# A change to a kernel

A Trainium2 kernel in Tile. Each change is traced through the code before it is run; then its result is given, and at the end why.

## The inputs

From the reference program:

~~~python
D_MODEL = 1024
BATCH = 1
SEQ = 256
DEPTH = 1
CTX_LEN = 256
GRID_W = 64
EPS = 1e-6
ATT_HEADS = 8
ATT_KV_HEADS = 2
ATT_GROUP = ATT_HEADS // ATT_KV_HEADS
HEAD_DIM = 128
ROPE_PAIRS_PER_AXIS = HEAD_DIM // 4
ROPE_THETA = 10000.0
Q_BLOCK = 128
GLA_HEADS = 4
GLA_DK = 64
GLA_DV = 128
GLA_RANK = 16
GLA_TAU = 16.0
GLA_CHUNK = 64
HY_WIDTH = 512
HY_ORDER = 2
HY_BANDS = 16
HY_EMB = 1 + 2 * HY_BANDS
HY_FFN = 64
HY_DECAY_SLOW = -math.log(1e-2) / 1.5
HY_DECAY_FAST = -math.log(1e-2) / 0.3
N_EXPERTS = 16
N_GROUPS = 4
EXPERTS_PER_GROUP = N_EXPERTS // N_GROUPS
TOP_K = 2
D_EXPERT = 512
N_BRANCH = 3
ATT_Q_W = ATT_HEADS * HEAD_DIM
ATT_KV_W = ATT_KV_HEADS * HEAD_DIM
GLA_K_W = GLA_HEADS * GLA_DK
GLA_V_W = GLA_HEADS * GLA_DV
KV_SPLITS = (ATT_KV_W, ATT_KV_W, GLA_K_W, GLA_V_W, 2 * GLA_RANK)
REST_SPLITS = (ATT_Q_W, GLA_K_W, GLA_V_W, 3 * HY_WIDTH, N_BRANCH * D_MODEL)
N_KV_COLS = sum(KV_SPLITS)
N_IN = N_KV_COLS + sum(REST_SPLITS)
DEPTH_2 = 2
PLE_DIM = 256
def setup_inputs(seed=0):
    out = dict(first_inputs(seed))
    for name, value in second_inputs(seed + 1).items():
        if name != "x":
            out[name + "_2"] = value
    return out
def setup_inputs(seed=0):
    import zlib
    import numpy as np
    out = dict(_drawn_inputs(seed))
    spreads = {}
    factors = {'q_norm_g': 8.0,
     'k_norm_g': 8.0,
     'gla_ba': 8.0,
     'gla_norm_g': 5.134,
     'hy_conv_b': 4.454,
     'hy_pos_b1': 8.0,
     'hy_sin_freq': 8.0,
     'hy_pos_b2': 5.719,
     'hy_decay': 2.85,
     'ab_q_norm_2': 8.0,
     'ab_kv_norm_2': 8.0,
     'c_subln_2': 8.0,
     'ffn_conv_b_2': 8.0}
    for name, (base, spread) in spreads.items():
        noise = np.random.default_rng([zlib.crc32(name.encode()), seed]).standard_normal(out[name].shape)
        drawn = base * np.exp(spread * noise) if base else spread * noise
        out[name] = jnp.asarray(drawn.astype(out[name].dtype))
    for name, factor in factors.items():
        out[name] = (out[name] * factor).astype(out[name].dtype)
    return out
~~~

## The kernel

This version passes the check below. Parts that the changes do not touch are left out, as marked.

~~~python
import math
from contextlib import ExitStack
import numpy as np
import concourse.bass as bass
import concourse.tile as tile
from concourse import mybir
F32 = mybir.dt.float32
F32R = mybir.dt.float32r
I32 = mybir.dt.int32
AF = mybir.ActivationFunctionType
OP = mybir.AluOpType
AX = mybir.AxisListType.X
PSUM = bass.MemoryType.PSUM
N = 256
D = 1024
# ... lines 16 to 29 left out
def shape_constants():
# ... lines 31 to 33 left out
    same = (s // 64) == (t // 64)
# ... lines 35 to 49 left out
    one["slots"] = np.tile(np.arange(64)[None, :] / 16, (128, 2))
# ... lines 51 to 86 left out
    lnc = np.where(cnt > 0, np.log(np.maximum(cnt, 1)), -1e30).reshape(2, 128, 256)
    one["lnc"] = lnc.transpose(1, 0, 2).reshape(128, 512)
    cols, groups, at, n = {}, {}, [], 0
    for g, names in CGROUPS.items():
        start = n
        for k in names.split():
            v = np.asarray(one[k], dtype=f32)
            cols[k] = (g, slice(n - start, n - start + v.shape[1]))
            at.append(v)
            n += v.shape[1]
        groups[g] = slice(start, n)
# ... lines 98 to 106 left out
def lay_out(I):
# ... lines 108 to 113 left out
    ak = w_in[:, 0:256].reshape(D, 2, 128)[:, :, eo].reshape(D, 256)
    aq = w_in[:, 1312:2336].reshape(D, 8, 128)[:, :, eo].reshape(D, 1024)
# ... lines 116 to 127 left out
    wg, wu, wd = (I["moe_w_" + k][0] for k in ("gate", "up", "down"))
    out["moe_gu"] = np.concatenate([pack(np.concatenate([wg[e], wu[e]], 1), 2, 1024) for e in range(N_EXP)], 0)
    out["moe_down"] = np.concatenate([pack(wd[e], 2, 1024) for e in range(N_EXP)], 0)
    ab = I["ab_w_in_2"][0]
    out["ab_a"] = pack(ab[:, :1536], 4, 512)
    out["ab_c"] = pack(ab[:, 1536:], 4, 336)
    out["ab_q"] = pack(I["ab_w_q_up_2"][0], 3, 384)
    out["ab_kv"] = pack(I["ab_w_kv_up_2"][0], 2, 1024)
    out["ab_out"] = pack(I["ab_w_out_2"][0], 4, 512)
    out["c_qkv"] = pack(I["c_w_qkv_2"][0], 4, 512)
    out["c_out"] = pack(I["c_w_out_2"][0], 4, 512)
    for i in range(2):
# ... lines 140 to 143 left out
        out[f"ple_proj{i}"] = pack(I["ple_w_proj_2"][i], 2, 1024)
# ... lines 145 to 153 left out
    for i in range(2):
        par[f"fconv_w{i}"] = np.stack([feat(I["ffn_conv_w_2"][i, j]) for j in range(3)], 1).reshape(128, 66)
        par[f"fconv_b{i}"] = feat(I["ffn_conv_b_2"][i])
        for k in ("ln_mix", "ln_ffn"):
# ... lines 158 to 174 left out
    for i in range(2):
        for k in ("ln_mix", "ln_ffn"):
# ... lines 177 to 179 left out
for _i in range(2):
    PAR += [(f"fconv_w{_i}", 66), (f"fconv_b{_i}", 22)]
    for _k in ("ln_mix", "ln_ffn"):
# ... lines 183 to 185 left out
def offsets(spec):
    out, n = {}, 0
    for k, w in spec:
        out[k] = slice(n, n + w)
        n += w
    return out, n
PCOLS, NPAR = offsets(PAR)
ROWS = {"row_a": offsets(ROW_A), "row_b": offsets(ROW_B)}
def stream_order():
    o = []
# ... lines 196 to 203 stand in the diff
    add("w_aq", 0, 4, 4, 512)
    add("w_gkq", 0, 2, 4, 512)
    add("w_gv", 0, 2, 4, 512)
    add("w_ga", 0, 1, 8, 32, "")
    m2 = 0
    for b in range(3):
# ... lines 210 to 221 left out
                add("w_br_gla" if b == 1 else "w_br_hy", j, j + 1, 4, 512, "c")
                add("mod2", m2, m2 + 2, 1, 2048, None)
                m2 += 2
    halves("w_out")
    for e in range(N_EXP + 1):
        if e < N_EXP:
# ... lines 228 to 245 stand in the diff
            if j in range(1, 10):
                add(f"ffn_down{i}", j - 1, j, 2, 1024)
        add(f"ffn_down{i}", 9, 11, 2, 1024)
        add(f"ple_gate{i}", 0, 4, 4, 512)
    return o
BUFS = {"u8": 19, "u4": 8, "u2": 6, "u1": 3, "uh": 4, "us": 7}
# ... lines 252 to 255 left out
class Side:
    def __init__(self):
        self.jobs = []
    def add(self, gen):
        self.jobs.append(gen)
        return gen
    def tick(self, n=1):
        for _ in range(n):
            for g in list(self.jobs):
                if next(g, self) is self:
                    self.jobs.remove(g)
    def finish(self, g):
        while g in self.jobs:
            self.tick()
def program(ctx, tc, A, out, dump=None):
    nc = tc.nc
    dump = dump or (lambda *a: None)
    ctx.enter_context(tc.manual_schedule())
    sb = ctx.enter_context(tc.tile_pool(name="sb", bufs=1))
    pp = ctx.enter_context(tc.tile_pool(name="pp", bufs=8, space=PSUM))
    V, S, G, P = nc.vector, nc.scalar, nc.gpsimd, nc.tensor
    uid = [0]
    def T(shape, name, dt=F32, tag=None):
        n = 4
        for s in shape[1:]:
            n *= s
        if tag is None:
            for t, lim in (("us", 128), ("uh", 512), ("u1", 1024), ("u2", 2048), ("u4", 4096), ("u8", 8192)):
                if n <= lim:
                    tag = t
                    break
        uid[0] += 1
        t = sb.tile(list(shape), dt, tag=tag, bufs=BUFS.get(tag, 1), name=f"{name}{uid[0]}")
        return t
    def T2(shape, name):
        n = 4 * math.prod(shape[1:])
        if n > 4096:
            return T(shape, name + "H", F32R), T(shape, name + "L", F32R)
        t = T([shape[0], 2, *shape[1:]], name, F32R)
        return t[:, 0], t[:, 1]
    def PS(name="ps"):
        uid[0] += 1
        t = pp.tile([128, 512], F32, tag="ps", bufs=8, name=f"{name}{uid[0]}")
        return t
    def mm3(ps, aH, aL, bH, bL, start, stop):
        P.matmul(ps, aH, bH, start=start, stop=False)
        P.matmul(ps, aH, bL, start=False, stop=False)
        P.matmul(ps, aL, bH, start=False, stop=stop)
    def split(h, l, src):
        S.activation(h, src, AF.Copy)
        V.tensor_tensor(l, src, h, op=OP.subtract)
    def bcast(ap, cols):
        return bass.AP(tensor=ap.tensor, offset=ap.offset, ap=[[0, 128], [1, cols]])
    def rsqrt(v, n, tag="us"):
        y = T([128, n], "rs", tag=tag)
# ... lines 311 to 319 left out
    raws, halves = {}, {}
    pos = {"raw": 0, "split": 0, "take": 0}
    def load(depth=None):
        at = order[pieces[min(pos["take"], len(pieces) - 1)][0]][0]
        while pos["raw"] < len(order) and len(raws) < (depth or RAW.get(at, RAW[None])):
# ... lines 325 to 327 left out
            nc.sync.dma_start(t.rearrange("p k c -> p (k c)"), A[name][b])
            raws[i] = t
            pos["raw"] += 1
    def stream():
        load()
        here = pieces[pos["take"]][0]
        while pos["split"] < len(pieces) and len(halves) <= AHEAD.get(order[here][0], AHEAD[None]):
            i, u = pieces[pos["split"]]
# ... lines 336 to 338 left out
            if cut is not None:
# ... lines 340 to 347 left out
                halves[i, u] = T2(list(w.shape), "w")
                split(*halves[i, u], w)
                if u == n - 1:
                    raws.pop(i)
                    load()
            pos["split"] += 1
    def take(name, b, u=0):
        i, v = pieces[pos["take"]]
        assert order[i][:2] == (name, b) and u == v, (order[i], v, name, b, u)
        stream()
        pos["take"] += 1
        return halves.pop((i, u)) if order[i][4] is not None else raws.pop(i)
    side = Side()
    def lin_tok(name, first, nk, xs, mts, cols, evac, tick=0, sub=None, cut=2, hold=0, ready=None):
        ps = {m: PS() for m in mts}
        at, n, kept = 0, nk * cut, []
        def go(m, w, at, last):
            c = sub.get(m, cols) if sub else cols
            kt = w[0].shape[1]
            for k in range(kt):
                h, l = xs(at + k, m)
                mm3(ps[m][:, :c], h, l, w[0][:, k, :c], w[1][:, k, :c], at + k == 0, last and k == kt - 1)
            if last:
                evac(m, ps[m])
        for i in range(n):
            w = take(name, first + i // cut, i % cut)
            if i == 0 and ready:
                ready(mts[0])
            for m in mts[:1] if i < hold else mts:
                go(m, w, at, i == n - 1)
            if i < hold:
                kept.append((w, at))
            at += w[0].shape[1]
            if i == min(hold, n) - 1:
                for m in mts[1:]:
                    if ready:
                        ready(m)
                    for w, a in kept:
                        go(m, w, a, i == n - 1 and a == kept[-1][1])
                kept = []
            if i % cut == cut - 1:
                side.tick(tick)
    def lin_feat(wh, wl, j, x, ps):
        kt = wh.shape[1]
        c = slice(j * 128, j * 128 + 128)
        for k in range(kt):
            h, l = x(k)
            mm3(ps, wh[:, k, c], wl[:, k, c], h, l, k == 0, k == kt - 1)
    def feat_block(name, b, x, per=1):
        for u in range(2):
            wh, wl = take(name, b, u)
            for j in range(per):
                g = u * per + j
                if g % 2 == 0:
                    ps = PS()
                lin_feat(wh, wl, j, x, ps[:, (g % 2) * 256:(g % 2) * 256 + 256])
                if g % 2:
                    yield ps
# ... lines 406 to 433 left out
    ident = C("ident")
# ... lines 435 to 438 left out
    st = {}
# ... lines 440 to 444 left out
        V.tensor_scalar(k, k, magic, None, op0=OP.subtract)
# ... lines 446 to 450 left out
    def hy_filters():
# ... lines 452 to 497 left out
        ab = []
# ... lines 499 to 601 left out
    def by_k(pair):
        return lambda k: (pair[0][:, k], pair[1][:, k])
    def xs_of(pair):
        def f(k, m):
            c = slice(m * 128, m * 128 + 128)
            return pair[0][:, k, c], pair[1][:, k, c]
        return f
# ... lines 609 to 615 left out
    def soft_rows(ps, n, scale, bias_scale):
        mx = T([128, 1], "mx")
        V.tensor_reduce(mx, ps, axis=AX, op=OP.max)
# ... lines 619 to 622 left out
        S.activation(e, ps, AF.Exp, bias=nb, scale=scale, accum_out=sm)
        rs = T([128, 1], "rsum")
        V.reciprocal(rs, sm)
        return e, rs
    def attention():
# ... lines 628 to 660 left out
        vH, vL = T2([128, 4, 256], "v")
# ... lines 662 to 677 left out
        qT = []
# ... lines 679 to 689 left out
        probs, pts = {}, {}
        def scores(u):
# ... lines 692 to 697 left out
            e, rs = soft_rows(ps, 512, sc, sc)
            V.tensor_scalar(e, e, rs, None, op0=OP.mult)
            probs[u] = e
        def turn(u):
# ... lines 702 to 708 left out
            pH, pL = pts[h]
            split(pH[:, :, m], pL[:, :, m], ps.rearrange("p (k t) -> p k t", k=4))
        def weigh(h):
            ps = PS()
            pH, pL = (t.rearrange("p k m t -> p k (m t)") for t in pts.pop(h))
# ... lines 714 to 748 left out
    wh, wl = take("w_ga", 0)
    ps = PS()
# ... lines 751 to 754 left out
    def gla():
# ... lines 756 to 793 left out
        ps = PS()
# ... lines 795 to 819 left out
        def direction(d):
            w, Sf = "fb"[d], states[:, d]
            for i in ((0, 1), (1, 0))[d]:
# ... lines 823 to 827 left out
                qk, ke = T([128, 2, 256], "qk"), T([128, 256], "ke")
# ... lines 829 to 843 left out
                qa = T([128, 4, 512], "gqa", F32R)
# ... lines 845 to 897 left out
        yH, yL = T2([128, 4, 256], "yg")
# ... lines 899 to 926 left out
    def hyena_cols():
        uc = st["uc"] = [T([128, 4, 256], "uc") for _ in range(3)]
        cw = Pc("conv_w").rearrange("p (j c) -> p j c", j=3)
        for b in range(6):
# ... lines 931 to 938 left out
            side.tick()
    def hyena():
        load_consts("fwd", S)
        load_consts("inv", S)
        fH, fL = T2([128, 2, 512], "fwd")
        split(fH, fL, C("fwd").rearrange("p (m f) -> p m f", m=2))
        invH, invL = T2([128, 4, 256], "inv")
        split(invH, invL, C("inv").rearrange("p (k t) -> p k t", k=4))
        zH, zL = T2([128, 2, 512], "z")
        x1 = T([128, 2, 512], "x1t")
        for m in range(2):
            ps = PS()
            for c in range(4):
                P.transpose(ps[:, c * 128:c * 128 + 128], st["uc"][2][:, c, m * 128:m * 128 + 128], ident)
            split(zH[:, m], zL[:, m], ps)
            ps = PS()
            for c in range(4):
                P.transpose(ps[:, c * 128:c * 128 + 128], st["uc"][0][:, c, m * 128:m * 128 + 128], ident)
            S.activation(x1[:, m], ps, AF.Copy)
        yield
        for o in range(2):
            YH, YL = T2([128, 4, 512], "Y")
            sp = st["spec"][o]
            sC, sD = sp[:, 0], sp[:, 1]
            for ft in range(2):
                pr, pi = PS(), PS()
                for ps, b in ((pr, 0), (pi, 256)):
                    for m in range(2):
                        c = slice(b + ft * 128, b + ft * 128 + 128)
                        mm3(ps, fH[:, m, c], fL[:, m, c], zH[:, m], zL[:, m], m == 0, m == 1)
# ... lines 969 to 978 left out
                split(YH[:, ft], YL[:, ft], a)
                split(YH[:, 2 + ft], YL[:, 2 + ft], c)
                yield
            if o == 0:
                zH, zL = T2([128, 2, 512], "z")
                for m in range(2):
                    ps = PS()
                    for k in range(4):
                        c = slice(m * 128, m * 128 + 128)
                        mm3(ps, invH[:, k, c], invL[:, k, c], YH[:, k], YL[:, k], k == 0, k == 3)
                    z = T([128, 512], "zt")
                    V.tensor_tensor(z, ps, x1[:, m], op=OP.mult)
                    split(zH[:, m], zL[:, m], z)
                yield
            else:
                yH, yL = T2([128, 4, 256], "yh")
                st["yhy"] = (yH, yL)
                for c2 in range(2):
                    ps = PS()
                    for a in range(2):
                        c = slice((2 * c2 + a) * 128, (2 * c2 + a) * 128 + 128)
                        for k in range(4):
                            mm3(ps[:, a * 256:a * 256 + 256], YH[:, k, c], YL[:, k, c], invH[:, k], invL[:, k], k == 0, k == 3)
                    y = T([128, 2, 256], "yt")
                    V.tensor_tensor(y, ps.rearrange("p (a t) -> p a t", a=2), st["uc"][1][:, 2 * c2:2 * c2 + 2], op=OP.mult)
                    split(yH[:, 2 * c2:2 * c2 + 2], yL[:, 2 * c2:2 * c2 + 2], y)
        dump("yhyH", yH)
        dump("yhyL", yL)
    side.finish(hyf)
    hyj0 = hyena()
    def start(g, after):
        while after in side.jobs or (g is hyj0 and "uc" not in st):
            yield
        yield from g
    glj = side.add(start(glj, att))
    hyj = side.add(start(hyj0, glj))
    acc2, mod2 = {}, []
    def mod_block(i):
        hf, k = divmod(i, 8)
        w = take("mod2", i)
# ... lines 1019 to 1021 left out
        if k == 7:
            r = T([128, 512], "mrow")
            S.activation(r, acc2.pop(hf), AF.Copy)
# ... lines 1025 to 1029 left out
            for q in range(2):
                t = T([128, D], "mod2")
                for n in range(2):
                    S.activation(t[:, n * 512:n * 512 + 512], ps[2 * q + n], AF.Copy)
                mod2.append(t)
    bm = T([128, 2, 512], "bm")
    for hf in range(2):
        for j in range(4):
            S.dma_start(bm[32 * j:32 * j + 1, hf], A["b_mod2"][:, hf * 2048 + j * 512:hf * 2048 + j * 512 + 512])
    msum = mH = mL = None
    n_mod = 0
    for b, br in ((2, "att"), (1, "gla"), (0, "hy")):
        if br == "gla":
            hyena_cols()
        g = T([128, 8, 256], "gate")
        for j in range(4):
            ps, = feat_block("w_brg", 4 * b + j, by_k(hs[0]))
            S.activation(g[:, 2 * j:2 * j + 2], ps.rearrange("p (a t) -> p a t", a=2), AF.Copy)
# ... lines 1048 to 1050 left out
            side.tick()
# ... lines 1052 to 1054 left out
        side.finish({"att": att, "gla": glj, "hy": hyj}[br])
        y = st["y" + br]
        ys = y.__getitem__ if br == "att" else by_k(y)
        if br == "hy":
            mH, mL = T2([128, 8, 256], "m")
        per = 2 if br == "att" else 4
        for i in range(8 // per):
            for j, ps in enumerate(feat_block("w_br_" + br, i, ys, per // 2)):
                c = slice(per * i + 2 * j, per * i + 2 * j + 2)
# ... lines 1064 to 1067 left out
                if br == "hy":
                    split(mH[:, c], mL[:, c], msum[:, c])
            side.tick()
# ... lines 1071 to 1076 left out
    dump("mH", mH)
    gate1, shift2, scale2, gate2 = mod2
    def lin_sq(name, xs, evac, between=None):
        ps = {(m, n): PS() for m in range(2) for n in range(2)}
        kept = []
        def go(m, n, kk, w):
            for k in range(2):
                h, l = xs(kk + k, m)
                mm3(ps[m, n], h, l, w[0][:, k], w[1][:, k], kk + k == 0, kk + k == 7)
# ... lines 1086 to 1094 stand in the diff
        for w in kept:
            go(1, *w)
        evac(1, [ps[1, n] for n in range(2)])
    load_row("row_b")
    g2n = T([128, D], "g2n")
    S.dma_start(g2n, bcast(A["norm2_g"], D))
    V.scalar_tensor_tensor(scale2, scale2, 1.0, g2n, op0=OP.add, op1=OP.mult)
    x1 = T([128, 2, D], "x1")
    xt = T([128, 2, D], "x")
    S.dma_start(xt, A["x"].rearrange("(m p) d -> p m d", p=128))
    h2H, h2L = T2([128, 2, D], "h2")
    h2T = T([128, 8, 256], "h2T")
    h2s = {}
    def ev_out(m, ps):
        for n in range(2):
            c = slice(n * 512, n * 512 + 512)
# ... lines 1111 to 1113 left out
        j = T([128, D], "junk2")
        S.activation(j, x1[:, m], AF.Square, accum_out=ss)
        V.tensor_scalar(ss, ss, 1 / D, 1e-6, op0=OP.mult, op1=OP.add)
        r = rsqrt(ss, 1)
        h = T([128, D], "h2")
        V.scalar_tensor_tensor(h, x1[:, m], r, scale2, op0=OP.mult, op1=OP.mult)
        V.tensor_tensor(h, h, shift2, op=OP.add)
        h2s[m] = h
    lin_sq("w_out", xs_of((mH, mL)), ev_out)
    load(RAW["moe_gu"])
    dump("x1", x1)
    psr = PS()
    rw = Pc("router_w").rearrange("p (k e) -> p k e", k=8)
    for m in range(2):
        c = slice(m * 128, m * 128 + 128)
        for k4 in range(2):
            ps = PS()
            for k in range(4):
                P.transpose(ps[:, k * 128:k * 128 + 128], h2s[m][:, (4 * k4 + k) * 128:(4 * k4 + k) * 128 + 128], ident)
            S.activation(h2T[:, 4 * k4:4 * k4 + 4, c], ps.rearrange("p (k t) -> p k t", k=4), AF.Copy)
# ... lines 1134 to 1137 left out
        return T(shape, name, tag="us")
    sc = R(E3, "scores")
    S.activation(sc.rearrange("p m e -> p (m e)"), psr[:, :32], AF.Tanh, scale=0.5)
    for m in range(2):
        S.activation(h2H[:, m], h2s[m], AF.Copy)
    V.tensor_scalar(sc, sc, 0.5, 0.5, op0=OP.mult, op1=OP.add)
# ... lines 1144 to 1151 left out
    V.tensor_reduce(gs, pr, axis=AX, op=OP.max)
# ... lines 1153 to 1155 left out
        V.tensor_reduce(mx, v, axis=AX, op=OP.max)
        p = R(shape, "fp")
        V.tensor_tensor(p, v, mx.unsqueeze(2).to_broadcast(shape), op=OP.is_equal)
        V.tensor_tensor(p, p, prio.unsqueeze(1).to_broadcast(shape), op=OP.mult)
        V.tensor_reduce(mx, p, axis=AX, op=OP.max)
        V.tensor_tensor(p, p, mx.unsqueeze(2).to_broadcast(shape), op=OP.is_equal)
# ... lines 1162 to 1166 left out
    V.tensor_tensor(sel, sel, ing, op=OP.mult)
    V.tensor_scalar(ing, ing, big, -big, op0=OP.mult, op1=OP.add)
    V.tensor_tensor(sel, sel, ing, op=OP.add)
# ... lines 1170 to 1173 left out
    V.tensor_tensor(mask, oh1, oh2, op=OP.add)
    V.tensor_tensor(gates, mask, sc, op=OP.mult)
    den = R([128, 2], "den")
    V.tensor_reduce(den, gates, axis=AX, op=OP.add)
    V.reciprocal(den, den)
    V.tensor_tensor(gates, gates, den.unsqueeze(2).to_broadcast(E3), op=OP.mult)
    dump("gates", gates)
    ps = PS()
    P.matmul(ps[:, 0:16], C("up"), mask[:, 0], start=True, stop=True)
    P.matmul(ps[:, 16:32], C("up"), mask[:, 1], start=True, stop=False)
# ... lines 1184 to 1195 left out
    with tc.If(full > CAP):
# ... lines 1197 to 1201 left out
        for e in range(N_EXP):
            def fetch(k, i):
                t = fw[turn[0] % 3]
                turn[0] += 1
                nc.sync.dma_start(t.rearrange("p k c -> p (k c)"), A["moe_" + k][i])
# ... lines 1207 to 1214 left out
            for m in range(2):
# ... lines 1216 to 1219 left out
                for k in range(4):
                    P.transpose(ps[:, k * 128:k * 128 + 128], hf[:, k * 128:k * 128 + 128], ident)
                S.activation(ht, ps, AF.Copy)
            ws = [fetch("down", 2 * e + i) for i in range(2)]
            for n in range(2):
                for m in range(2):
                    ps = fps[m]
                    for k in range(4):
                        P.matmul(ps, hts[m][:, k * 128:k * 128 + 128], ws[k // 2][:, k % 2, n * 512:n * 512 + 512], start=k == 0, stop=k == 3)
# ... lines 1229 to 1232 left out
    V.tensor_scalar(keep, most, float(CAP), None, op0=OP.is_le)
    V.tensor_scalar(gates, gates, keep, None, op0=OP.mult)
    pa = [[PS("pa") for _ in range(2)] for _ in range(2)]
    for m in range(2):
        for n in range(2):
            P.matmul(pa[m][n], ident, x1[:, m, n * 512:n * 512 + 512], start=True, stop=False)
    g2 = T([128, 512], "g2")
    for n in range(2):
        S.activation(g2[n * 64:n * 64 + 64], gate2[n * 64:n * 64 + 64, n * 512:n * 512 + 512], AF.Copy)
    grouped = {}
    def gather(e):
# ... lines 1244 to 1246 left out
                V.tensor_scalar(dp[:, m, a].rearrange("p d s -> p (d s)"), C("slots"), rank[:, m, e + a:e + a + 1],
                                mask[:, m, e + a:e + a + 1], op0=OP.is_equal, op1=OP.mult)
# ... lines 1249 to 1259 left out
        ps = PS()
# ... lines 1261 to 1264 left out
        S.activation(back, ps.rearrange("p (a t) -> p a t", a=2), AF.Copy)
        yield
        ps = PS()
# ... lines 1268 to 1275 left out
    S.dma_start(posi, A["pos"])
# ... lines 1277 to 1279 left out
    for w, n in (("a", 8), ("b", 16)):
# ... lines 1281 to 1287 left out
        V.tensor_scalar(k, k, magic, None, op0=OP.subtract)
# ... lines 1289 to 1291 left out
        c2, s2 = T([128, 2, 2, n], "c2", tag="uh"), T([128, 2, 2, n], "s2", tag="uh")
# ... lines 1293 to 1300 left out
    low, high = slice(0, 64), slice(64, 128)
    def gate_up(e, i, ps):
        w = take("moe_gu", 4 * e + i)
# ... lines 1304 to 1307 left out
        if i == 3:
            t = T([128, 512], "gu")
            S.activation(t, ps, AF.Copy)
            gated[e] = t
    def hidden(e):
        t = gated.pop(e)
        ps = PS()
        for f in range(4):
            P.transpose(ps[:, f * 128:f * 128 + 128], t[:, f * 128:f * 128 + 128], ident)
# ... lines 1317 to 1321 left out
    def down(e):
        hid = hids.pop(e)
        _, back, gsl = grouped.pop(e)
        ps = PS()
        for i in range(2):
            w = take("moe_down", 2 * e + i)
# ... lines 1328 to 1330 left out
        yH, yL = T2([128, 512], "y")
        y = T([128, 512], "y")
        V.scalar_tensor_tensor(y, ps, gsl, g2, op0=OP.mult, op1=OP.mult)
        split(yH, yL, y)
        done[e] = (yH, yL, back)
    def combine(e):
        yH, yL, back = done.pop(e)
        for m in range(2):
            for w, y in enumerate((yH, yL)):
                for n, q in enumerate((low, high)):
                    P.matmul(pa[m][n], back[q, m * 128:m * 128 + 128], y[q], start=False, stop=e == N_EXP - 1 and w == 1)
    side.finish(side.add(gather(0)))
    for e in range(N_EXP + 1):
        if e < N_EXP:
            if e % 2 == 0 and e + 2 < N_EXP:
                nxt = side.add(gather(e + 2))
            ps = PS()
            for i in range(4):
# ... lines 1349 to 1353 left out
                if i > 1:
                    side.tick()
            if e % 2 and e + 1 < N_EXP:
                side.finish(nxt)
# ... lines 1358 to 1363 left out
    x = T([128, 2, D], "x2")
    def sum_x(m):
        for n in range(2):
            c = slice(n * 512, n * 512 + 512)
            if n:
                V.tensor_copy(x[:, m, c], pa[m][n])
            else:
                S.activation(x[:, m, c], pa[m][n], AF.Copy)
    def feat_tile(hl, src, m, nk, affine=None):
        c = slice(m * 128, m * 128 + 128)
        for k4 in range(0, nk, 4):
            w = min(4, nk - k4)
            ps = PS()
            for a in range(w):
                P.transpose(ps[:, a * 128:a * 128 + 128], src[:, m, (k4 + a) * 128:(k4 + a) * 128 + 128], ident)
            v = ps[:, :w * 128].rearrange("p (a t) -> p a t", a=w)
            if affine:
                t = T([128, 4, 128], "aff")
                for a in range(w):
                    k = k4 + a
                    S.activation(t[:, a], v[:, a], AF.Identity, scale=affine[0][:, k:k + 1], bias=affine[1][:, k:k + 1])
                v = t[:, :w]
            split(hl[0][:, k4:k4 + w, c], hl[1][:, k4:k4 + w, c], v)
    def to_feat(src, nk):
        hl = T2([128, nk, 256], "x")
        for m in range(2):
            feat_tile(hl, src, m, nk)
        return hl
    def rope2(v, w, m, nh):
        c2, s2 = rot[w]
        n = c2.shape[3]
        t = T([128, nh, 2, n], "rp", tag="u1")
        v4 = v.rearrange("p h (t n) -> p h t n", t=2)
        for a in range(2):
            V.tensor_tensor(t[:, :, a], v4[:, :, 1 - a], s2[:, m, a].unsqueeze(1).to_broadcast([128, nh, n]), op=OP.mult)
        V.tensor_tensor(v, v, c2[:, m].rearrange("p t n -> p (t n)").unsqueeze(1).to_broadcast([128, nh, 2 * n]), op=OP.mult)
        V.tensor_tensor(v4, v4, t, op=OP.add)
    def soft(ps, scale, add=None):
        p2 = ps.rearrange("p (m t) -> p m t", m=2)
        e = T([128, 2, 256], "pe")
        if add is not None:
            V.scalar_tensor_tensor(e, p2, scale, add, op0=OP.mult, op1=OP.add)
            p2, scale = e, 1.0
        nb, sm = T([128, 2], "nb2"), T([128, 2], "sm2")
        V.tensor_reduce(nb, p2, axis=AX, op=OP.max)
        V.tensor_scalar(nb, nb, -scale, None, op0=OP.mult)
        for m in range(2):
# ... lines 1411 to 1416 stand in the diff
            c = slice(m * 128, m * 128 + 128)
            for a in range(2):
# ... lines 1419 to 1430 stand in the diff
        probs, pts = {}, {}
# ... lines 1432 to 1441 stand in the diff
            for a in range(2):
                pH, pL = pts.pop(2 * p + a)
                for k in range(2):
                    mm3(ps[:, a * 256:a * 256 + 256], vH[:, k, v], vL[:, k, v], pH[:, k], pL[:, k], k == 0, k == 1)
            for a in range(2):
                q = slice(a * 64, a * 64 + 64)
                split(yH[q, base + p], yL[q, base + p], ps[q, a * 256:a * 256 + 256])
        for p in range(6):
            if p < 4:
                scores(p)
            if p > 1:
# ... lines 1453 to 1487 stand in the diff
                j = T([128, 384], "j3")
                S.activation(j[:, :w], lat[:, m, c0:c0 + w], AF.Square, accum_out=ss[:, m:m + 1])
            V.tensor_scalar(ss, ss, 1 / w, 1e-6, op0=OP.mult, op1=OP.add)
            r = rsqrt(ss, 2)
            for m in range(2):
# ... lines 1493 to 1501 stand in the diff
        kb = T([128, 2, 8, 96], "kb")
        vbH, vbL = T2([128, 2, 8, 64], "vb")
        ps = {(m, n): PS() for m in range(2) for n in range(2)}
        for u in range(2):
            wh, wl = take("ab_kv", 0, u)
            for m in range(2):
                h, l = xs_of(ckv)(u, m)
                for n in range(2):
                    mm3(ps[m, n], h, l, wh[:, 0, n * 512:n * 512 + 512], wl[:, 0, n * 512:n * 512 + 512], u == 0, u == 1)
        for m in range(2):
            for n in range(2):
                p3 = ps[m, n].rearrange("p (h d) -> p h d", h=4)
                S.activation(kb[:, m, 4 * n:4 * n + 4, :64], p3[:, :, :64], AF.Copy)
                split(vbH[:, m, 4 * n:4 * n + 4], vbL[:, m, 4 * n:4 * n + 4], p3[:, :, 64:])
            V.tensor_copy(kb[:, m, :, 64:], lat[:, m, 640:].unsqueeze(1).to_broadcast([128, 8, 32]))
            rope2(qb[:, m].rearrange("p (h d) -> p h d", h=8)[:, :, 64:], "b", m, 8)
        side.tick()
        bT = []
        for t in (qb.rearrange("p m (h d) -> p m h d", h=8), kb):
            h_, l_ = T2([96, 8, 256], "bT")
            for h in range(0, 8, 2):
                ps = PS()
                for a in range(2):
# ... lines 1525 to 1538 stand in the diff
        lp = T([128, 256], "lamv")
        S.dma_start(lp, bcast(A["lam"], 256))
        lp = lp.rearrange("p (a b d) -> p a b d", a=2, b=2)
        V.tensor_tensor(pr, lp[:, :, 0], lp[:, :, 1], op=OP.mult)
        l2 = T([128, 2], "lam2")
        V.tensor_reduce(l2, pr, axis=AX, op=OP.add)
        S.activation(l2, l2, AF.Exp)
# ... lines 1546 to 1548 left out
        yH, yL = T2([128, 8, 256], "yc")
        def attention(hf, qT, kT, vH, vL):
            probs, pts = {}, {}
            def get(j):
                h, q = j // 2, slice((j % 2) * 64, (j % 2) * 64 + 64)
                return qT[0][q, h], qT[1][q, h], kT[0][q, h], kT[1][q, h]
            def scores(h):
                es = []
                for a, ps in enumerate(score_pair(get, h)):
                    e, rs = soft(ps, 0.125)
                    if a:
                        V.tensor_tensor(rs, rs, lam.to_broadcast([128, 2]), op=OP.mult)
                    es.append((e, rs))
# ... lines 1562 to 1565 left out
                probs[h] = e0
            po = []
            def weigh(h):
                if not po:
                    po.extend((PS("oc0"), PS("oc1")))
                pH, pL = pts.pop(h)
                v = slice(h * 128, h * 128 + 128)
                for m in range(2):
                    c = slice(m * 128, m * 128 + 128)
                    for k in range(2):
                        mm3(po[m][:, v], pH[:, k, c], pL[:, k, c], vH[:, k, v], vL[:, k, v], k == 0, k == 1)
            for h in range(6):
# ... lines 1578 to 1581 left out
                if 0 < h < 5:
                    pts[h - 1] = turn_head(probs.pop(h - 1))
# ... lines 1584 to 1597 left out
            for k2 in range(2):
                ps = PS()
                for a in range(2):
                    for m in range(2):
                        P.transpose(ps[:, a * 256 + m * 128:a * 256 + m * 128 + 128], o[:, m, (2 * k2 + a) * 128:(2 * k2 + a) * 128 + 128], ident)
                k = 4 * hf + 2 * k2
                split(yH[:, k:k + 2], yL[:, k:k + 2], ps.rearrange("p (a t) -> p a t", a=2))
        jobs = []
        for n in range(2):
            q, k = T([128, 2, 512], "qc"), T([128, 2, 512], "kc")
            for w, t in ((0, q), (1, k)):
                lin_tok("c_qkv", 4 * w + 2 * n, 2, xs, range(2), 512, lambda m, ps: S.activation(t[:, m], ps, AF.Copy), tick=1)
                for m in range(2):
                    rope2(t[:, m].rearrange("p (h d) -> p h d", h=8)[:, :, :16], "a", m, 8)
            vH, vL = T2([128, 2, 512], "vc")
            lin_tok("c_qkv", 8 + 2 * n, 2, xs, range(2), 512, lambda m, ps: split(vH[:, m], vL[:, m], ps), tick=1)
            if n:
                side.finish(jobs[0])
# ... lines 1616 to 1622 stand in the diff
        for n in range(2):
            V.bn_stats(bs[:, n], v[:, m, n * 512:n * 512 + 512])
        mv = T([128, 2], "mv")
        V.bn_aggr(mv, bs)
        w = T([128, 1], "var")
        V.tensor_scalar(w, mv[:, 1:2], 1e-5, None, op0=OP.add)
        r = rsqrt(w, 1)
        V.tensor_scalar(v[:, m], v[:, m], mv[:, 0:1], r, op0=OP.subtract, op1=OP.mult)
    def layer(x, kind, i, run):
        v = T([128, 2, D], "v")
        def evac(m, ps):
            for n in range(2):
                c = slice(n * 512, n * 512 + 512)
                V.scalar_tensor_tensor(v[:, m, c], x[:, m, c], ALPHA, ps[n], op0=OP.mult, op1=OP.add)
            norm_rows(v, m)
        run(evac)
        gb = T([128, 2, D], "gb")
        S.dma_start(gb.rearrange("p a d -> p (a d)"), bcast(A[f"{kind}_gb{i}"], 2 * D))
# ... lines 1641 to 1652 stand in the diff
        hid, ws = {}, {}
        def down(j, m, k):
            hH, hL = hid[j]
            if (j, k) not in ws:
                ws[j, k] = take(f"ffn_down{i}", j, k)
            wh, wl = ws[j, k]
            c = slice(m * 128, m * 128 + 128)
            for n in range(2):
                v = slice(n * 512, n * 512 + 512)
                mm3(pd[m][n], hH[:, k, c], hL[:, k, c], wh[:, 0, v], wl[:, 0, v], j == 0 and k == 0, j == 10 and k == 1)
# ... lines 1663 to 1669 stand in the diff
                S.activation(d, u, AF.Identity, bias=fb[:, q:q + 1], scale=fw[:, 1, q:q + 1])
                V.scalar_tensor_tensor(d[:, 1:], u[:, :255], fw[:, 0, q:q + 1], d[:, 1:], op0=OP.mult, op1=OP.add)
                V.scalar_tensor_tensor(d[:, :255], u[:, 1:], fw[:, 2, q:q + 1], d[:, :255], op0=OP.mult, op1=OP.add)
            S.activation(c, c, AF.Gelu_apprx_tanh)
            V.tensor_tensor(c, c, pq[1].rearrange("p (a t) -> p a t", a=2), op=OP.mult)
            hid[j] = T2([128, 2, 256], "fh")
            split(*hid[j], c)
            if 0 < j < 10:
                for k in range(2):
                    for m in range(2):
                        down(j - 1, m, k)
        for j, m, k in ((9, 0, 0), (9, 0, 1), (9, 1, 0), (10, 0, 0), (10, 0, 1), (9, 1, 1), (10, 1, 0), (10, 1, 1)):
# ... lines 1682 to 1716 stand in the diff
            S.activation(s, ps, AF.Sigmoid)
            V.tensor_tensor(s, s, pq[:, m, c], op=OP.mult)
            V.tensor_tensor(x[:, m, c], x[:, m, c], s, op=OP.add)
            if i == 1:
                nc.sync.dma_start(out[0, m * 128:m * 128 + 128, c], x[:, m, c])
        for n in range(2):
            lin_tok(f"ple_gate{i}", 2 * n, 2, xs_of(xf), range(2), 512, lambda m, ps: evac(m, n, ps),
                    hold=0 if n else 4, ready=None if n else ready)
        dump(f"xp{i}", x)
# ... lines 1726 to 1729 left out
def build(nc, arrays, dump_outs=None):
    A = {k: nc.dram_tensor("in_" + k, a.shape, mybir.dt.from_np(a.dtype), kind="ExternalInput").ap() for k, a in arrays.items()}
    out = nc.dram_tensor("out_0_dram", (1, N, D), F32, kind="ExternalOutput").ap()
    with tile.TileContext(nc) as tc, ExitStack() as ctx:
        program(ctx, tc, A, out, dump_outs(nc) if dump_outs else None)
# ... lines 1735 to 1742 left out
~~~

## The check

Each version is built for the chip and then run in the instruction-level simulator with its race detector on. The run must end, and the outputs must be finite and agree with the reference within bounds. A version can fail by a data race, a semaphore race, a deadlock, NaN or inf, wrong values, a read of memory that it has not written, or a refusal by the build. The simulator fills memory that was never written with NaN and refuses most reads of bytes that still belong to an earlier tile. Tile gives a tile its slot at its first write; tiles of one tag take their slots in the order in which the code first writes them, while other ready work may be reordered; a deadlock over slots is found when the kernel is built.

## Change 1, to the kernel above

~~~diff
--- before.py
+++ after.py
@@ -196,8 +196,10 @@
     def add(name, lo, hi, kt, cols, cut="k"):
         for i in range(lo, hi):
             o.append((name, i, kt, cols, cut))
-    def halves(name):
+    def halves(name, layer=None):
         for i in (0, 2, 1, 3):
+            if i == 1 and layer is not None:
+                add(f"ple_proj{layer}", 0, 1, 2, 1024)
             add(name, i, i + 1, 4, 512)
     add("mod1", 0, 8, 1, 2048, None)
     add("w_kv", 0, 2, 4, 512)
@@ -228,18 +230,17 @@
             add("moe_gu", 4 * e, 4 * e + 4, 2, 1024, None)
         if e:
             add("moe_down", 2 * e - 2, 2 * e, 2, 1024, None)
+    add("ab_c", 0, 4, 4, 336)
     add("ab_a", 0, 6, 4, 512)
-    add("ab_c", 0, 4, 4, 336)
     add("ab_q", 0, 2, 3, 384, "3")
     add("ab_kv", 0, 1, 2, 1024)
-    halves("ab_out")
+    halves("ab_out", 0)
     for i in range(2):
         if i:
             for n in range(2):
                 for w in range(3):
                     add("c_qkv", 4 * w + 2 * n, 4 * w + 2 * n + 2, 4, 512)
-            halves("c_out")
-        add(f"ple_proj{i}", 0, 1, 2, 1024)
+            halves("c_out", 1)
         for j in range(11):
             add(f"ffn_gate{i}", j, j + 1, 8, 256, "c")
             add(f"ffn_up{i}", j, j + 1, 8, 256, "c")
@@ -1086,9 +1087,13 @@
         for kh in range(2):
             for n in range(2):
                 for u in range(2):
-                    kept.append((n, kh * 4 + u * 2, take(name, 2 * n + kh, u)))
-                    go(0, *kept[-1])
-                side.tick()
+                    w = (n, kh * 4 + u * 2, take(name, 2 * n + kh, u))
+                    go(0, *w)
+                    if kh:
+                        kept.append(w)
+                    else:
+                        go(1, *w)
+                    side.tick()
             if kh == 0 and between:
                 between()
         evac(0, [ps[0, n] for n in range(2)])
@@ -1411,6 +1416,10 @@
             S.activation(e[:, m], p2[:, m], AF.Exp, bias=nb[:, m:m + 1], scale=scale, accum_out=sm[:, m:m + 1])
         V.reciprocal(sm, sm)
         return e, sm
+    def diagonal(r):
+        d = T([128, 128], "diag", tag="uh")
+        S.activation(d, ident, AF.Copy, scale=r)
+        return d
     def score_pair(get, p):
         banks = [PS(), PS()]
         for m in range(2):
@@ -1419,12 +1428,17 @@
                 qh, ql, kh, kl = get(2 * p + a)
                 mm3(banks[a][:, m * 256:m * 256 + 256], qh[:, c], ql[:, c], kh, kl, True, True)
         return banks
-    def turn_head(e):
+    def turn_head(e, rs=None):
         h, l = T2([128, 2, 256], "pp")
         ps = PS()
         for m in range(2):
+            d = diagonal(rs[:, m:m + 1]) if rs is not None else None
             for k in range(2):
-                P.transpose(ps[:, (k * 2 + m) * 128:(k * 2 + m) * 128 + 128], e[:, m, k * 128:k * 128 + 128], ident)
+                o, i = ps[:, (k * 2 + m) * 128:(k * 2 + m) * 128 + 128], e[:, m, k * 128:k * 128 + 128]
+                if rs is None:
+                    P.transpose(o, i, ident)
+                else:
+                    P.matmul(o, i, d, start=True, stop=True)
         split(h, l, ps.rearrange("p (k t) -> p k t", k=2))
         return h, l
     def pair_attention(get, scale, add, vH, vL, y, base):
@@ -1432,10 +1446,7 @@
         yH, yL = y
         def scores(p):
             for a, ps in enumerate(score_pair(get, p)):
-                e, rs = soft(ps, scale, add)
-                for m in range(2):
-                    V.tensor_scalar(e[:, m], e[:, m], rs[:, m:m + 1], None, op0=OP.mult)
-                probs[2 * p + a] = e
+                probs[2 * p + a] = soft(ps, scale, add)
         def weigh(p):
             ps = PS()
             v = slice(p * 128, p * 128 + 128)
@@ -1453,35 +1464,41 @@
                 weigh(p - 2)
             if 0 < p < 5:
                 for a in range(2):
-                    pts[2 * p - 2 + a] = turn_head(probs.pop(2 * p - 2 + a))
+                    pts[2 * p - 2 + a] = turn_head(*probs.pop(2 * p - 2 + a))
             yield
+    def load_p(i):
+        pt = T([128, 2, 256], "pt")
+        S.dma_start(pt, A[f"p{i}"].rearrange("(k p) t -> p k t", p=128))
+        hl = T2([128, 2, 256], "p")
+        split(*hl, pt)
+        return hl
+    def ple_proj(i, p):
+        o = T([128, 2, D], "pq")
+        ws = [take(f"ple_proj{i}", 0, k) for k in range(2)]
+        for m in range(2):
+            for n in range(2):
+                ps = PS("pq")
+                for k in range(2):
+                    h, l = xs_of(p)(k, m)
+                    c = slice(n * 512, n * 512 + 512)
+                    mm3(ps, h, l, ws[k][0][:, 0, c], ws[k][1][:, 0, c], k == 0, k == 1)
+                S.activation(o[:, m, n * 512:n * 512 + 512], ps, AF.Copy)
+                side.tick()
+        return o
     def mixer_ab(x, evac):
         load_consts("win", S)
+        p = load_p(0)
         lnc = C("lnc").rearrange("p (m t) -> p m t", m=2)
         xf = T2([128, 8, 256], "x")
         xs = xs_of(xf)
-        qk = [T([128, 2, 512], "qa"), T([128, 2, 512], "ka")]
         def ready(m):
             sum_x(m)
             feat_tile(xf, x, m, 8)
+        lat = T([128, 2, 672], "lat")
         for n in range(2):
-            lin_tok("ab_a", 2 * n, 2, xs, range(2), 512, lambda m, ps: S.activation(qk[n][:, m], ps, AF.Copy),
+            lin_tok("ab_c", 2 * n, 2, xs, range(2), 336, lambda m, ps: S.activation(lat[:, m, n * 336:n * 336 + 336], ps[:, :336], AF.Copy),
                     hold=0 if n else 4, ready=None if n else ready)
         dump("x2", x)
-        vH, vL = T2([128, 2, 512], "va")
-        for m in range(2):
-            for t in qk:
-                rope2(t[:, m].rearrange("p (h d) -> p h d", h=8)[:, :, :16], "a", m, 8)
-        lin_tok("ab_a", 4, 2, xs, range(2), 512, lambda m, ps: split(vH[:, m], vL[:, m], ps))
-        qT, kT = (to_feat(t, 4) for t in qk)
-        y = T2([128, 8, 256], "ab")
-        def get_a(h):
-            q = slice((h % 2) * 64, (h % 2) * 64 + 64)
-            return qT[0][q, h // 2], qT[1][q, h // 2], kT[0][q, h // 2], kT[1][q, h // 2]
-        ja = side.add(pair_attention(get_a, 0.125, lnc, vH, vL, y, 0))
-        lat = T([128, 2, 672], "lat")
-        for n in range(2):
-            lin_tok("ab_c", 2 * n, 2, xs, range(2), 336, lambda m, ps: S.activation(lat[:, m, n * 336:n * 336 + 336], ps[:, :336], AF.Copy), tick=1)
         for c0, w, g in ((0, 384, "ab_q_g"), (384, 256, "ab_kv_g")):
             ss = T([128, 2], "ss3")
             for m in range(2):
@@ -1493,9 +1510,25 @@
                 V.scalar_tensor_tensor(lat[:, m, c0:c0 + w], lat[:, m, c0:c0 + w], r[:, m:m + 1], Rc(g), op0=OP.mult, op1=OP.mult)
         for m in range(2):
             rope2(lat[:, m, 640:].unsqueeze(1), "b", m, 1)
+        qk = [T([128, 2, 512], "qa"), T([128, 2, 512], "ka")]
+        def ev_qk(n, m, ps):
+            S.activation(qk[n][:, m], ps, AF.Copy)
+            rope2(qk[n][:, m].rearrange("p (h d) -> p h d", h=8)[:, :, :16], "a", m, 8)
+        vH, vL = T2([128, 2, 512], "va")
+        for n in range(3):
+            lin_tok("ab_a", 2 * n, 2, xs, range(2), 512, (lambda m, ps: ev_qk(n, m, ps)) if n < 2 else lambda m, ps: split(vH[:, m], vL[:, m], ps))
+            if n == 0:
+                cq = to_feat(lat, 3)
+                ckv = to_feat(lat[:, :, 384:], 2)
+            else:
+                t = to_feat(qk[n - 1], 4)
+                qT, kT = (t, None) if n == 1 else (qT, t)
+        y = T2([128, 8, 256], "ab")
+        def get_a(h):
+            q = slice((h % 2) * 64, (h % 2) * 64 + 64)
+            return qT[0][q, h // 2], qT[1][q, h // 2], kT[0][q, h // 2], kT[1][q, h // 2]
+        ja = side.add(pair_attention(get_a, 0.125, lnc, vH, vL, y, 0))
         side.tick()
-        cq = to_feat(lat, 3)
-        ckv = to_feat(lat[:, :, 384:], 2)
         qb = T([128, 2, 768], "qb")
         for n in range(2):
             lin_tok("ab_q", n, 1, xs_of(cq), range(2), 384, lambda m, ps: S.activation(qb[:, m, n * 384:n * 384 + 384], ps[:, :384], AF.Copy), tick=1, cut=3)
@@ -1525,14 +1558,20 @@
                     for m in range(2):
                         P.transpose(ps[:96, a * 256 + m * 128:a * 256 + m * 128 + 128], t[:, m, h + a], ident)
                 split(h_[:, h:h + 2], l_[:, h:h + 2], ps[:96].rearrange("p (a t) -> p a t", a=2))
+                if h % 4:
+                    side.tick()
             bT += [h_, l_]
-            side.tick()
         f = "p m h d -> p m (h d)"
         jb = side.add(pair_attention(lambda h: [t[:, h] for t in bT], 96 ** -0.5, None, vbH.rearrange(f), vbL.rearrange(f), y, 4))
+        side.tick()
         side.finish(ja)
-        lin_sq("ab_out", xs_of(y), evac, between=lambda: side.finish(jb))
+        def between():
+            st["pq"] = ple_proj(0, p)
+            side.finish(jb)
+        lin_sq("ab_out", xs_of(y), evac, between=between)
         dump("abH", y[0])
     def mixer_c(x, evac):
+        p = load_p(1)
         xs = xs_of(to_feat(x, 8))
         lam = T([128, 1], "lam")
         pr = T([128, 2, 64], "lamp")
@@ -1616,7 +1655,10 @@
             qT, kT = to_feat(q, 4), to_feat(k, 4)
             jobs.append(side.add(attention(n, qT, kT, vH, vL)))
         side.finish(jobs[0])
-        lin_sq("c_out", xs_of((yH, yL)), evac, between=lambda: side.finish(jobs[1]))
+        def between():
+            st["pq"] = ple_proj(1, p)
+            side.finish(jobs[1])
+        lin_sq("c_out", xs_of((yH, yL)), evac, between=between)
         dump("ycH", yH)
     def norm_rows(v, m):
         bs = T([128, 2, 6], "bs")
@@ -1641,12 +1683,11 @@
         f = T2([128, 8, 256], "x")
         def feats(m):
             feat_tile(f, v, m, 8, (Pc(f"{kind}_g{i}"), Pc(f"{kind}_b{i}")))
-        def rest():
-            for m in range(2):
-                V.tensor_tensor(v[:, m], v[:, m], gb[:, 0], op=OP.mult)
-                V.tensor_tensor(v[:, m], v[:, m], gb[:, 1], op=OP.add)
+        def rest(m):
+            V.tensor_tensor(v[:, m], v[:, m], gb[:, 0], op=OP.mult)
+            V.tensor_tensor(v[:, m], v[:, m], gb[:, 1], op=OP.add)
         return v, f, feats, rest
-    def ffn(i, xf, evac):
+    def ffn(i, xf, evac, ready):
         pd = [[PS("pd") for _ in range(2)] for _ in range(2)]
         fw = Pc(f"fconv_w{i}").rearrange("p (j c) -> p j c", j=3)
         fb = Pc(f"fconv_b{i}")
@@ -1663,7 +1704,18 @@
             if m:
                 ws.pop((j, k))
         for j in range(11):
-            pq = [ps for w in ("gate", "up") for ps in feat_block(f"ffn_{w}{i}", j, by_k(xf))]
+            if j:
+                pq = [ps for w in ("gate", "up") for ps in feat_block(f"ffn_{w}{i}", j, by_k(xf))]
+            else:
+                pq, kept = [PS(), PS()], []
+                for m in range(2):
+                    ready(m)
+                    c = slice(m * 128, m * 128 + 128)
+                    for g in range(4):
+                        if m == 0:
+                            kept.append(take(f"ffn_{('gate', 'up')[g // 2]}{i}", 0, g % 2))
+                        lin_feat(*kept[g], 0, lambda k: (xf[0][:, k, c], xf[1][:, k, c]),
+                                 pq[g // 2][:, (g % 2) * 256 + m * 128:(g % 2) * 256 + m * 128 + 128])
             c = T([128, 2, 256], "fc")
             for a in range(2):
                 u, d, q = pq[0][:, a * 256:a * 256 + 256], c[:, a], 2 * j + a
@@ -1682,35 +1734,16 @@
             down(j, m, k)
             if (j, k) == (10, 1):
                 evac(m, pd[m])
-    def ple_proj(i):
-        pH, pL = T2([128, 2, 256], "p")
-        pt = T([128, 2, 256], "pt")
-        S.dma_start(pt, A[f"p{i}"].rearrange("(k p) t -> p k t", p=128))
-        split(pH, pL, pt)
-        o = T([128, 2, D], "pq")
-        ps = {(m, n): PS("pq") for n in range(2) for m in range(2)}
-        for k in range(2):
-            wh, wl = take(f"ple_proj{i}", 0, k)
-            for m in range(2):
-                h, l = xs_of((pH, pL))(k, m)
-                for n in range(2):
-                    mm3(ps[m, n], h, l, wh[:, 0, n * 512:n * 512 + 512], wl[:, 0, n * 512:n * 512 + 512], k == 0, k == 1)
-        for m in range(2):
-            for n in range(2):
-                S.activation(o[:, m, n * 512:n * 512 + 512], ps[m, n], AF.Copy)
-        return o
     for i in range(2):
         x, xf, feats, rest = layer(x, "ln_mix", i, lambda evac: (mixer_c if i else mixer_ab)(x, evac))
-        feats(0)
-        pq = ple_proj(i)
-        feats(1)
-        rest()
-        dump(f"xa{i}", x)
-        x, xf, feats, rest = layer(x, "ln_ffn", i, lambda evac: ffn(i, xf, evac))
+        pq = st.pop("pq")
         def ready(m):
             feats(m)
-            if m:
-                rest()
+            rest(m)
+        x, xf, feats, rest = layer(x, "ln_ffn", i, lambda evac: ffn(i, xf, evac, ready))
+        def ready(m):
+            feats(m)
+            rest(m)
         def evac(m, n, ps):
             c = slice(n * 512, n * 512 + 512)
             s = T([128, 512], "sig")
~~~

### Trace

1. Hunks in order.
- `halves(name, layer=None)`: puts `ple_proj{layer}` before block 1. `ab_c` now goes ahead of `ab_a`.
- `lin_sq`: both row tiles run in the first half, only the second half is kept, and there is a tick per piece (4 PSUM banks `ps[m, n]`).
- `diagonal`: new tile of 512 B per partition, tag `uh`, written by ScalarE.
- `turn_head(e, rs)`: a matmul with the diagonal replaces transpose plus the VectorE scaling. `pair_attention.scores` stores `(e, rs)`, so `rs` (tag `us`) lives longer.
- `load_p`, `ple_proj`: the pair `p` (tag `u4`) is held across the mixer, `pq` is `u8`, and there is one bank per product.
- `mixer_ab`: `lat` first, then `ab_a`, with `ja` started later and ticks moved.
- `mixer_c`: `between` calls `ple_proj(1, p)`.
- `layer`/`ffn`: `rest(m)`, and `ready(m)` inside block 0 of the FFN.

2. Does the stream order match the takes? `halves("ab_out", 0)` gives ab_out 0, 2, ple_proj0, ab_out 1, 3. `lin_sq` takes `2 * n + kh`: 0 and 2 for `kh` 0, then `between()` takes ple_proj pieces 0 and 1, then 1 and 3. `w_out` passes no layer and keeps its old order. `ab_c` 0..3 comes before `ab_a` 0..5, as the two `lin_tok` loops take them. Layer 1 is the same with `c_out`. The assertion in `take` holds.

3. Are the `lin_sq` sums complete? `kh` 0: kk is 0, 2 for each n, both m. `kh` 1: kk is 4, 6, m 0 at once and m 1 from `kept`. Start falls at index 0 and stop at 7, each once per bank. `evac(0)` reads `ps[0, n]` after both n have their four pieces. Correct sums.

4. PSUM in `lin_sq` plus side work: 4 banks held, `po` of `mixer_c` 2, a score pair 2, which makes 8. The score banks are freed by `soft` without later PE work, and `ple_proj` needs one bank afterwards. Eight are enough.

5. Is the diagonal product right? `P.matmul(o, i, d)` computes `i.T @ d`. `i` is `[128 q, 128 k]`, `d` is the identity scaled per row by `rs[q]`. The result at `[k, q]` is `e[q, k] * rs[q]`, which is the wanted transpose with normalisation. `scale=r` is a `[128, 1]` pointer operand, which the Trainium skill's ScalarE page allows. Each product has start and stop True in a disjoint column range of one bank. A later `first_mm` clears bits and not data (PSUM page), so finished ranges stay. Values are sound.

6. Where does `d` live? `T([128, 128], "diag", tag="uh")`: 512 B, and `BUFS` has `"uh": 4`. Who else holds `uh` then? Before the mixers, `for w, n in (("a", 8), ("b", 16))` runs `c2, s2 = T([128, 2, 2, n], "c2", tag="uh"), T([128, 2, 2, n], "s2", tag="uh")`. Two trips of two tiles fill 4 slots out of 4. `rope2` reads them through `c2, s2 = rot[w]`, with `n = c2.shape[3]`, which fits these shapes. The line that stores into `rot` is left out; the printed shapes and indexing agree with these tiles.

7. When do those four come free? The "a" pair is read again in `mixer_c` by `rope2(..., "a", m, 8)`, so it stays through all of `mixer_ab`. The "b" pair is last read by `rope2(qb[...], "b", m, 8)`, after the `ab_kv` products. Before that read no `uh` slot is free. `rope2` itself takes its scratch with `tag="u1"`, so it does not add to the count.

8. When is the first diagonal written? `ja = side.add(pair_attention(...))`, then `side.tick()` runs p = 0: `scores(0)` only, since `0 < p` fails. Next, `lin_tok("ab_q", n, 1, ..., tick=1, cut=3)`: for n = 0, i runs 0, 1, 2 and at i = 2 `side.tick(1)` runs p = 1: `scores(1)`, then `turn_head(*probs.pop(0))`. `rs` is set, so `diagonal(rs[:, 0:1])` is written here, as a fifth `uh` tile.

9. Can later work free a slot first? The needed release is the `qb` rope, which needs all of `qb`, so also `ab_q` n = 1. Its PSUM tiles are first written after the `ps` of `turn_head`, in code order for tag `ps`. That `ps` has as its first write `P.matmul(o, i, d, ...)`, which reads `d`. So: `d` waits for the "b" pair's release, that waits for `rope2(qb)`, that for `ab_q` n = 1, that for the `ps` tile of `turn_head`, that for `d`. Reordering other ready work does not break the cycle, because both tag orders are fixed.

10. Could the old code have met this? The earlier `turn_head` used the shared `ident` and no `uh` tile, and normalisation was in place in `e`. The demand is new. In `mixer_c`, `pr` of `[128, 2, 64]` is 512 B and lands in `uh`, but by then the "b" pair is free.

11. Remaining places. `u4` gains `p` for the length of the mixer, next to `ckv`, `pts` and the `ab_q` halves; how many halves are ahead depends on `AHEAD`, which is left out, so this stays open. `us` holds two more `rs` pairs of 7 slots; two heads are pending plus transients, which looks close but not decisive. The lambda that calls `ev_qk` binds n late, yet is called inside its own trip. In FFN block 0, `kept[g]` has four pieces, `feats(m)` fills the columns of m before `lin_feat` reads them, and the four ranges of 128 columns per bank are disjoint. `rest(m)` writes `v` after `feats(m)` has read it, and Tile orders that pair. `gb` is loaded in `layer` before either.

12. Weighing: the products, stream order and PSUM counts hold. The `uh` tag has four slots, all held by the rotation tables when the first diagonal is written, and the cycle exists on every schedule. It would be met when the kernel is built, before any value is compared. The forecast is a deadlock over slots; the only softness is the unseen `rot` assignment.

Verdict before the run: it deadlocks (chance of passing: 7 in 100).

### Result

The version deadlocked.

~~~text
DeadlockException: Deadlock detected!
Tile diag1111_7909 (needed by I-7910, InstActivation from kernel.py::1421) is waiting for a slot of tag 'uh' of pool 'sb' (bufs=4); all of that tag's slots are held by c2725_5845, c2729_5863, s2726_5846, s2730_5864.
If the tiles on a line above must be live at the same time, raise bufs= for their tag or give some of them another tag.
  line 1773, in kernel: build(nc, arrays)
  line 1766, in build: with tile.TileContext(nc) as tc, ExitStack() as ctx:
~~~

## Why change 1 failed

Another version passed the same check. Against the failing version:

~~~diff
--- before.py
+++ after.py
@@ -1417,7 +1417,7 @@
         V.reciprocal(sm, sm)
         return e, sm
     def diagonal(r):
-        d = T([128, 128], "diag", tag="uh")
+        d = T([128, 128], "diag", tag="u1")
         S.activation(d, ident, AF.Copy, scale=r)
         return d
     def score_pair(get, p):
~~~

The new `diagonal` asks for `T([128, 128], "diag", tag="uh")`, and `BUFS` gives `uh` four slots. The loop `for w, n in (("a", 8), ("b", 16))` writes two tiles per trip, `c2` and `s2`, both with `tag="uh"`. These four are the holders that the message names.

The "a" pair is read again in `mixer_c`. The "b" pair is read last by `rope2(qb[...], "b", m, 8)`, after `ab_q` and `ab_kv`. The job `ja` is ticked once before `ab_q`, and `tick=1` inside it advances the job to its second trip, where `turn_head(*probs.pop(...))` writes the first diagonal. No slot can be free by then: the tables wait for code that is written later. The message does not print the cycle's other edges. Likely they run through tags whose first writes keep code order, such as `ps`: the bank of `turn_head` is first written by a matmul that reads `d`, and the remaining products that `qb` needs take later banks.

The rule, one slot per live tile of a tag with first writes in code order, comes from the stated behaviour of Tile and the message. The repair's `tag="u1"` moves the diagonal to a tag that the tables do not hold, which cures the cause. The former `turn_head` used only `ident` and took no `uh` slot.

On a chip. The build stops while the instructions are being ordered, so no program exists and nothing reaches a chip.

The trace in hindsight. Steps 6 to 9 decided it: four `uh` slots, four table tiles, and a first diagonal before the last read of the "b" pair.

Step 4 is loose: its count of 8 is already the full pool, so "Eight are enough" rests on the score banks being freed before `ple_proj` takes one; the pass settles that the banks suffice for the build.

Step 11 undercounts `us`: `scores(p)` stores two heads before `turn_head` pops the previous two, so up to four `rs` tiles are live within a trip, not two. Step 6 rested on the left-out assignment to `rot`; the message, naming two `c2` and two `s2` tiles as holders, settles it. Step 11 left open `u4` with the unseen `AHEAD`, and `us` with seven slots; the passing version keeps both demands, so neither blocks the build. The cycle through `ps` in step 9 remains likely, since the message names only the waiting tile and the holders.

To carry over. When a change adds a tile under an existing tag inside a side job, list the long-lived tiles of that tag and find each one's last read in code order; if they fill `bufs` and a last read comes after the new first write, look for a chain that makes that read wait on the new tile.
